# A change to a kernel

A Trainium2 kernel in raw Bass. Each change is traced through the code before it is run; then its result is given, and at the end why.

## The inputs

From the reference program:

~~~python
D_MODEL = 1024
BATCH = 1
SEQ = 256
DEPTH = 1
DEC_BATCH = 1
DEC_SEQ = 64
PAST_LEN = 128
CHUNK = 64
SSM_HEADS = 16
SSM_HEAD_DIM = 64
D_SSM = SSM_HEADS * SSM_HEAD_DIM
SSM_GROUPS = 2
D_STATE = 128
CONV_W = 4
D_CONV = D_SSM + 2 * SSM_GROUPS * D_STATE
SSD_CHUNK = CHUNK
ATT_HEADS = 8
ATT_HEAD_DIM = 64
D_ATT = ATT_HEADS * ATT_HEAD_DIM
LEFT_CHUNKS = 8
ATT_LEFT = LEFT_CHUNKS * CHUNK
BAND = ATT_LEFT + CHUNK
REL_CLIP = 128
ATT_SCALE = ATT_HEAD_DIM ** -0.5
D_MIX = D_SSM + D_ATT
D_IN_PROJ = D_SSM + D_CONV + SSM_HEADS + 3 * D_ATT
N_EXPERTS = 32
TOP_K = 4
D_FF = D_MODEL
SWIGLU_ALPHA = 1.702
SWIGLU_LIMIT = 7.0
MOE_BLOCK = 128
EPS = 1e-5
kernel_name = "hybrid_ssd_chunkattn_moe_stream_step"
_drawn_inputs = setup_inputs
def setup_inputs(seed: int = 0) -> dict:
    key = jax.random.key(seed)
    ks = jax.random.split(key, 25)
    f32 = jnp.float32
    nrm = lambda k, shape, s: jax.random.normal(k, shape, f32) * s
    att_rows = min(ATT_LEFT, PAST_LEN)
    dt0 = jnp.exp(jax.random.uniform(ks[10], (DEPTH, SSM_HEADS), f32, math.log(1e-3), math.log(1e-1)))
    return {
        'x_prompt': nrm(ks[0], (BATCH, SEQ, D_MODEL), 1.0),
        'x_sample': nrm(ks[1], (DEC_BATCH, DEC_SEQ, D_MODEL), 1.0),
        'cache_k': nrm(ks[2], (DEPTH, DEC_BATCH, att_rows, ATT_HEADS, ATT_HEAD_DIM), 1.0),
        'cache_v': nrm(ks[3], (DEPTH, DEC_BATCH, att_rows, ATT_HEADS, ATT_HEAD_DIM), 1.0),
        'state_conv': nrm(ks[4], (DEPTH, DEC_BATCH, CONV_W - 1, D_CONV), 1.0),
        'state_ssm': nrm(ks[5], (DEPTH, DEC_BATCH, SSM_HEADS, SSM_HEAD_DIM, D_STATE), 0.1),
        'norm_mix_g': 1.0 + nrm(ks[6], (DEPTH, D_MODEL), 0.02),
        'w_in': nrm(ks[7], (DEPTH, D_MODEL, D_IN_PROJ), D_MODEL ** -0.5),
        'conv_w': nrm(ks[8], (DEPTH, CONV_W, D_CONV), CONV_W ** -0.5),
        'conv_b': nrm(ks[9], (DEPTH, D_CONV), 0.02),
        'dt_bias': dt0 + jnp.log(-jnp.expm1(-dt0)),
        'a_log': jnp.log(jax.random.uniform(ks[11], (DEPTH, SSM_HEADS), f32, 1.0, 16.0)),
        'd_skip': 1.0 + nrm(ks[12], (DEPTH, SSM_HEADS), 0.1),
        'ssm_norm_g': 1.0 + nrm(ks[13], (DEPTH, D_SSM), 0.02),
        'att_norm_g': 1.0 + nrm(ks[14], (DEPTH, D_ATT), 0.02),
        'rel_bias_table': nrm(ks[15], (DEPTH, ATT_HEADS, 2 * REL_CLIP + 1), 0.1),
        'w_out': nrm(ks[16], (DEPTH, D_MIX, D_MODEL), D_MIX ** -0.5),
        'norm_ffn_g': 1.0 + nrm(ks[17], (DEPTH, D_MODEL), 0.02),
        'w_router': nrm(ks[18], (DEPTH, D_MODEL, N_EXPERTS), D_MODEL ** -0.5),
        'b_router': nrm(ks[19], (DEPTH, N_EXPERTS), 0.01),
        'w_gate_up': nrm(ks[20], (DEPTH, N_EXPERTS, D_MODEL, 2 * D_FF), D_MODEL ** -0.5),
        'b_gate_up': nrm(ks[21], (DEPTH, N_EXPERTS, 2 * D_FF), 0.02),
        'w_down': nrm(ks[22], (DEPTH, N_EXPERTS, D_FF, D_MODEL), D_FF ** -0.5),
        'b_down': nrm(ks[23], (DEPTH, N_EXPERTS, D_MODEL), 0.02),
        'norm_final_g': 1.0 + nrm(ks[24], (D_MODEL,), 0.02),
    }
def setup_inputs(seed=0):
    import zlib
    import numpy as np
    out = dict(_drawn_inputs(seed))
    spreads = {}
    factors = {'b_gate_up': 6.84, 'b_down': 7.736, 'norm_final_g': 2.837}
    for name, (base, spread) in spreads.items():
        noise = np.random.default_rng([zlib.crc32(name.encode()), seed]).standard_normal(out[name].shape)
        drawn = base * np.exp(spread * noise) if base else spread * noise
        out[name] = jnp.asarray(drawn.astype(out[name].dtype))
    for name, factor in factors.items():
        out[name] = (out[name] * factor).astype(out[name].dtype)
    return out
~~~

## The kernel

This version passes the check below. Parts that the changes do not touch are left out, as marked.

~~~python
import numpy as np
import concourse.bass as bass
from concourse import mybir
from contextlib import ExitStack
D = 1024
SP, SS = 256, 64
HEADS, P_HEAD, NSTATE, GROUPS = 16, 64, 128, 2
D_SSM = HEADS * P_HEAD
D_CONV = D_SSM + 2 * GROUPS * NSTATE
TAPS = 4
AH, AD = 8, 64
D_ATT = AH * AD
D_MIX = D_SSM + D_ATT
PAST = 128
CLIP = 128
NREL = 2 * CLIP + 1
NE, TOPK, F = 32, 4, 1024
EPS = 1e-5
ALPHA, LIMIT = 1.702, 7.0
NEG = -1.0e30
ROWS = [128, 128, 64]
NT = 3
HCOL = [0, 128, 259]
HC = 323
TCOL = [0, 128, 256]
TC = 320
KD = D // 128
CT = D_CONV // 128
XT = D_SSM // 128
MT = D_MIX // 128
SLOTS, SLOT = 6, 4096
FRONT_SLOTS = 5
CAP = 64
HALF = 512
C_Z, C_XBC, C_DT = 0, D_SSM, D_SSM + D_CONV
C_Q = C_DT + HEADS
W_IN_CHUNKS = [C_XBC, C_XBC + 512, C_XBC + 1024, C_Z, C_Z + 512, C_Q, C_Q + 512, C_Q + 1024]
N_IN, N_OUT = len(W_IN_CHUNKS), 3
FRONT = N_IN + N_OUT
GU_CHUNKS, DN_CHUNKS = 4, 2
EXPERT_SLOT = (1, 2, 3, 4, 0, 5)
N_GAIN, N_HEAD, N_LATE = 6, 6, 4
PART_ROWS = (0, 64, 96)
KEYS = ([128], [128, 128], [PAST, SS])
MAX_BLOCKS = NE + TC * TOPK // CAP
LANE_Q, LANE_K, LANE_V, LANE_STATE, LANES = 4, 10, 13, 15, 20
LANE_MIX = (9, 17)
SSD_PARTS, OUT_PARTS = 10, 16
START_IDLE = 5
def build(nc, x_prompt, x_sample, cache_k, cache_v, state_conv, state_ssm,
# ... lines 51 to 57 left out
    ALU = mybir.AluOpType
    ACT = mybir.ActivationFunctionType
    X = mybir.AxisListType.X
    ctx = ExitStack()
    with ctx:
        def sb(name, shape, dt=f32):
            return ctx.enter_context(nc.sbuf_tensor(name, shape, dt))
        def sem(name):
            return ctx.enter_context(nc.semaphore(name))
# ... lines 67 to 80 left out
        before = sb("before", [1, NE], i32)
# ... lines 82 to 86 left out
        with ExitStack() as early:
            def sb_early(name, shape):
                return early.enter_context(nc.sbuf_tensor(name, shape, f32))
# ... lines 90 to 99 left out
        def view(region, at, *dims):
            n = int(np.prod(dims))
            v = region[:, at:at + n]
            if len(dims) == 2:
                return v.rearrange("p (a b) -> p a b", b=dims[1])
            if len(dims) == 3:
                return v.rearrange("p (a b c) -> p a b c", b=dims[1], c=dims[2])
            return v
# ... lines 108 to 161 left out
        def remainder(t):
            return b_gu[:, t, :] if t < 2 else xrest[64:128]
        def middle_part(t):
            return xb[t][:, 1, :] if t < 2 else xb2[64:128, 0, :]
        def low_part(t):
            return xb[t][:, 2, :] if t < 2 else xb2[64:128, 1, :]
# ... lines 168 to 219 left out
        PS = ctx.enter_context(nc.psum_tensor("PS", [128, 8, 512], f32))
        table_d = nc.dram_tensor("bias_table_clipped", (AH, 383), f32)
# ... lines 222 to 236 left out
        def bank(b, rows=128):
            return PS[0:rows, b, :]
        def bc(ap, *shape):
            return ap.to_broadcast(list(shape))
        def slot_of(chunk):
            return chunk % FRONT_SLOTS
        def front_arrival(chunk):
            return 16 * (chunk // FRONT_SLOTS + 1)
        def expert_arrival(c):
            return 16 * (len(range(EXPERT_SLOT[c], FRONT, FRONT_SLOTS)) if EXPERT_SLOT[c] < FRONT_SLOTS else 0) + 16
        @block.sync
        def _(sp):
            def load(slot, k, src):
                sp.dma_start(ring[:, slot, :].rearrange("p (k n) -> p k n", k=k), src).then_inc(w_full[slot], 16)
            def wait_used(i):
                if i < 3:
                    sp.wait_ge(s["proj_mm"], 4 * i + 4)
                elif i < 5:
                    sp.wait_ge(s["proj_mm"], 12 + NT * (i - 2))
                elif i < N_IN:
                    sp.wait_ge(s["lane_mm"], (LANE_Q, LANE_K, LANE_V)[i - 5])
                elif i < N_IN + 2:
                    sp.wait_ge(s["out_mm"], SSD_PARTS)
                else:
                    sp.wait_ge(s["out_mm"], OUT_PARTS)
# ... lines 262 to 273 left out
            def load_expert(e, c):
                if c < GU_CHUNKS:
                    w, h, k0, k = w_gate_up[0], c // 2, 2 * (c % 2), 2
                else:
                    w, h, k0, k = w_down[0], c - GU_CHUNKS, 0, 4
                rows = w[bass.ds(e, 1)].rearrange("a (h p k) n -> p (a h) k n", h=2, p=128)
                load(EXPERT_SLOT[c], k, rows[:, h, k0:k0 + k, :])
# ... lines 281 to 313 left out
            def step(ins):
                npc[0] += 1
                ins.then_inc(s["pchain"], 1)
                pool.wait_ge(s["pchain"], npc[0])
# ... lines 318 to 336 left out
            def late(dst, src):
                pool.dma_start(dst, src).then_inc(s["late_in"], 16)
# ... lines 339 to 347 left out
            def state_out(n, dst):
                if n == 0:
                    pool.wait_ge(s["lane_ev"], LANE_STATE)
                else:
                    pool.wait_ge(s["hst_ev"], 2)
                pool.dma_start(dst[0, 0].rearrange("(c a) p n -> (a p) c n", a=2), s_out[n]).then_inc(s["sout_out"], 16)
            def residual(t):
                pool.wait_ge(s["sqrt2"], t + 1)
                if t < 2:
                    pool.wait_ge(s["lane_mm"], LANE_MIX[t])
                else:
                    pool.wait_ge(s["turn_mm"], 1)
                src = x_prompt[0, 128 * t:128 * t + 128, :] if t < 2 else x_sample[0, :, :]
                pool.dma_start(x[0:ROWS[t], t, :], src).then_inc(xres_in[t], 16)
            def bias_rows(m, arrived):
                for part in PART_ROWS:
                    pool.dma_start(b_gu[part:part + NE, m, :], b_gate_up[0][:, D * m:D * m + D]).then_inc(arrived, 16)
# ... lines 365 to 403 left out
            def step(ins):
                ac_n[0] += 1
                ins.then_inc(s["achain"], 1)
                act.wait_ge(s["achain"], ac_n[0])
            def gain(dst, src):
                act.dma_start(dst, src).then_inc(s["gain_in"], 16)
            def head(dst, src):
                act.dma_start(dst, src).then_inc(s["head_in"], 16)
# ... lines 412 to 433 left out
            def copy_rows(dst, t, cols, b, func=ACT.Copy):
                if t < 2:
                    return a.activation(dst[:, t, cols], PS[:, b, :], func)
                for q in range(2):
                    last = a.activation(dst[0:SS, t, cols.start + 256 * q:cols.start + 256 * q + 256],
                                        PS[64 * q:64 * q + 64, b, 0:256], func)
                return last
# ... lines 441 to 457 left out
            def lane():
                g[0] += 1
                act.wait_ge(s["lane_mm"], g[0])
                return lane_bank(g[0] - 1)
            def feature_out(c):
                a.activation(qk[:, c, :], PS[:, lane(), 0:HC], ACT.Copy).then_inc(s["lane_ev"], 1)
            def values_out(t):
                copy_rows(vt, t, slice(0, 512), lane()).then_inc(s["lane_ev"], 1)
            def keys_out(t):
                a.activation(kt[0:ROWS[t], t, :], PS[0:ROWS[t], lane(), :], ACT.Copy).then_inc(s["lane_ev"], 1)
            def mixed(t, k, b, at):
                return a.activation(mixS[:, k, TCOL[t]:TCOL[t] + ROWS[t]], PS[:, b, at:at + ROWS[t]], ACT.Identity,
                                    scale=gout[:, k:k + 1])
            def mixed_out(t, q):
                b = lane()
                for c in range(4):
                    last = mixed(t, 4 * q + c, b, 128 * c)
                last.then_inc(s["lane_ev"], 1)
            def state_rows(n, q, b):
                return a.activation(s_out[n][:, 4 * q:4 * q + 4, :], bank(b).rearrange("p (k n) -> p k n", k=4), ACT.Copy)
            def decays(t):
                rows = ROWS[t]
                act.wait_ge(s["gt_mm"], t + 1)
                a.activation(edec[0:rows, t, 0:32], PS[0:rows, 0, 0:32], ACT.Exp)
                a.activation(edec[:, t, 32:48], PS[:, 0, 32:48], ACT.Exp).then_inc(s["ed_ready"], 1)
            def segments_exp(i):
                rows = ROWS[i // 2]
                act.wait_ge(s["seg_mm"], i + 1)
                if i > 1:
                    act.wait_ge(s["y_mm"], i - 1)
                a.activation(ee2[i % 2][0:rows, :, 0:rows], seg_ps(PS, rows), ACT.Exp).then_inc(s["seg_exp"], 1)
            def norm_ssd(t):
                rows = ROWS[t]
                ss = stat[0:rows, 12 + 3 * t:14 + 3 * t]
                act.wait_ge(s["y_ev"], 2 * t + 2)
                for q in range(2):
                    step(a.activation(sq[0:rows], z[0:rows, t, 512 * q:512 * q + 512], ACT.Square, accum_out=ss[:, q:q + 1]))
                a.activation(ss, ss, ACT.Sqrt, scale=1.0 / 512, bias=stat[0:rows, 10:11]).then_inc(s["sqrt2"], 1)
            def norm_att(t):
                rows = ROWS[t]
                ss = stat[0:rows, 14 + 3 * t:15 + 3 * t]
                act.wait_ge(s["o_ready"], 2 * t + 2)
                step(a.activation(sq[0:rows], ot[0:rows, t, :], ACT.Square, accum_out=ss))
                a.activation(ss, ss, ACT.Sqrt, scale=1.0 / 512, bias=stat[0:rows, 10:11]).then_inc(s["sqrt5"], 1)
            def attended_out(t):
                rows = ROWS[t]
                act.wait_ge(s["att_mm"], t + 1)
                for c in range(4):
                    last = a.activation(mixA[:, c, TCOL[t]:TCOL[t] + rows], PS[:, att_turn_bank(t), 128 * c:128 * c + rows],
                                        ACT.Identity, scale=gout[:, 8 + c:9 + c])
                last.then_inc(s["mixA_ready"], 1)
            def exponents(i):
                t, rows = i // 2, ROWS[i // 2]
                nk = (128, 256, PAST + SS)[t]
                act.wait_ge(s["mx_ready"], i + 1)
                for h in range(4):
                    last = a.activation(sc[0:rows, h, 0:nk], sc[0:rows, h, 0:nk], ACT.Exp,
                                        bias=mx[0:rows, h:h + 1], accum_out=sm[0:rows, h:h + 1])
                last.then_inc(s["exp_ready"], 1)
# ... lines 517 to 577 left out
            def mean_square(t):
                rows = ROWS[t]
                act.wait_ge(s["out_ev"], (12, 14, OUT_PARTS)[t])
                step(a.activation(squares[0:rows], x[0:rows, t, :], ACT.Square, accum_out=stat[0:rows, t:t + 1]))
                a.activation(stat[0:rows, 3 + t:4 + t], stat[0:rows, t:t + 1], ACT.Sqrt,
                             scale=1.0 / D, bias=stat[0:rows, 10:11]).then_inc(s["sqrt3"], 1)
            def high_parts(t):
                act.wait_ge(s["xn_ready"], t + 1)
                a.activation(xb[t][0:ROWS[t], 0, :], xn[0:ROWS[t], t, :], ACT.Copy).then_inc(s["hi_ready"], 1)
            def middle_parts(t):
                act.wait_ge(s["rest_ready"], t + 1)
                a.activation(middle_part(t), remainder(t), ACT.Copy).then_inc(s["mid_ready"], 1)
            def normalised_rows(t):
                rows = ROWS[t]
                act.wait_ge(s["rstd_ready"], t + 1)
                a.activation(xn[0:rows, t, :], x[0:rows, t, :], ACT.Identity, scale=stat[0:rows, 6 + t:7 + t])\
                    .then_inc(s["xn_ready"], 1)
            def half_turned(t):
                rows = ROWS[t]
                act.wait_ge(s["hf_mm"], 2 * t + 2)
                a.activation(hfT[t][:, 4:8, :], PS[:, hf_banks(t)[1], :].rearrange("p (k n) -> p k n", k=4)[:, :, 0:rows],
                             ACT.Copy).then_inc(s["hf_act"], 1)
# ... lines 600 to 618 left out
            def expert_pass(b):
                act.wait_ge(s["g_ready"], b + 1)
                a.activation(sg, ug, ACT.Sigmoid, scale=ALPHA).then_inc(s["sig_ready"], 1)
                act.wait_ge(s["ct_mm"], b + 1)
                act.wait_ge(s["comb_mm"], 6 * b + 6)
                a.activation(place[:, :], PS[:, 5, 0:128 * NT], ACT.Copy).then_inc(s["c_ready"], 1)
                act.wait_ge(s["xe_mm"], b + 2)
                a.activation(xe, bank(3), ACT.Copy).then_inc(s["xe_ev"], 1)
                act.wait_ge(s["at_mm"], b + 1)
                a.activation(at.rearrange("p a b c -> p (a b c)"), bank(4), ACT.Copy).then_inc(s["at_ev"], 1)
                act.wait_ge(s["d_mm"], b + 1)
                a.activation(yy2[:, 0, :], bank(2), ACT.Copy).then_inc(s["yy_ready"], 1)
# ... lines 631 to 648 left out
            def step(ins):
                vc[0] += 1
                ins.then_inc(s["vchain"], 1)
                dve.wait_ge(s["vchain"], vc[0])
            dve.wait_ge(s["consts"], 1)
            v.memset(stat[:, 10:11], EPS).then_inc(s["eps_ready"], 1)
            def normalised(t):
                rows = ROWS[t]
                dve.wait_ge(s["ssq"], t + 1)
                step(v.reciprocal(stat[0:rows, 6 + t:7 + t], stat[0:rows, 3 + t:4 + t]))
                v.tensor_scalar(x[0:rows, t, :], x[0:rows, t, :], stat[0:rows, 6 + t:7 + t], None, ALU.mult)\
                    .then_inc(s["xnorm"], 1)
# ... lines 661 to 721 left out
            def heads(b, rows):
                return PS[0:rows, b, :].rearrange("p (h d) -> p h d", d=P_HEAD)
            def xh(i):
                return xs[0:ROWS[i // 2], i // 2, 512 * (i % 2):512 * (i % 2) + 512].rearrange("p (h d) -> p h d", d=P_HEAD)
            def segments(i):
                t, gg, rows = i // 2, i % 2, ROWS[i // 2]
                v.tensor_tensor(dau[0:rows, :, 0:rows], bc(dA[0:rows, t, 8 * gg:8 * gg + 8].unsqueeze(2), rows, 8, rows),
                                bc(upper[0:rows, 0:rows].unsqueeze(1), rows, 8, rows), ALU.mult)\
                    .then_inc(s["dau_ready"], 1)
# ... lines 731 to 752 left out
            def add_ssd(n):
                t, h, gg = (n // 4, n // 2 % 2, n % 2) if n < 8 else (2, n - 8, 0)
                if n % 4 == 0:
                    dve.wait_ge(xres_in[t], 16)
                dve.wait_ge(s["out_mm"], n + 1)
                if n:
                    dve.wait_ge(s["out_ev"], n)
                add_part(t, h, ssd_bank(n), stat[:, 12 + 3 * t + gg:13 + 3 * t + gg] if t < 2 else None)
            def add_att(n):
                t, h = n // 2, n % 2
                dve.wait_ge(s["out_mm"], SSD_PARTS + n + 1)
                dve.wait_ge(s["out_ev"], SSD_PARTS + n)
                add_part(t, h, att_bank(n), stat[:, 14 + 3 * t:15 + 3 * t])
# ... lines 766 to 830 left out
            def sums_turned(i):
                if i:
                    dve.wait_ge(s["o_ready"], i)
                step(v.reciprocal(rs[:, :], sm[:, :]))
            def attended(i):
                t, hg, rows = i // 2, i % 2, ROWS[i // 2]
                dve.wait_ge(s["pv_mm"], i + 1)
                v.tensor_tensor(ot[0:rows, t, 256 * hg:256 * hg + 256].rearrange("p (h b d) -> p b h d", b=2, d=AD),
                                PS[0:rows, 6, 0:256].rearrange("p (b h d) -> p b h d", b=2, d=AD),
                                bc(rs[0:rows, :].rearrange("p (b h) -> p b h", b=2).unsqueeze(3), rows, 2, 2, AD),
                                ALU.mult).then_inc(s["o_ready"], 1)
            def weights_turned(i):
                rows, nt = ROWS[i // 2], 8 if i > 1 else 4
                dve.wait_ge(s["pT_mm"], i + 1)
                v.tensor_copy(pT[:, 0:nt, 0:rows],
                              PS[:, 4:6, :].rearrange("p b (h n) -> p (b h) n", h=4)[:, 0:nt, 0:rows])\
                    .then_inc(s["pT_ready"], 1)
# ... lines 848 to 884 left out
            def rstd(t):
                rows = ROWS[t]
                dve.wait_ge(s["sqrt3"], t + 1)
                return v.reciprocal(stat[0:rows, 6 + t:7 + t], stat[0:rows, 3 + t:4 + t])
            def rest(t):
                dve.wait_ge(s["hi_ready"], t + 1)
                v.tensor_tensor(remainder(t), xn[0:ROWS[t], t, :], xb[t][0:ROWS[t], 0, :], ALU.subtract)\
                    .then_inc(s["rest_ready"], 1)
            def low_parts(t):
                dve.wait_ge(s["mid_ready"], t + 1)
                v.tensor_tensor(low_part(t), remainder(t), middle_part(t), ALU.subtract).then_inc(s["xb_ready"], 1)
            def turned(t):
                rows = ROWS[t]
                for h in range(2 if t == 2 else 1):
                    dve.wait_ge(s["hf_mm"], 2 * t + h + 1)
                    last = v.tensor_copy(hfT[t][:, 4 * h:4 * h + 4, :],
                                         PS[:, hf_banks(t)[h], :].rearrange("p (k n) -> p k n", k=4)[:, :, 0:rows])
                last.then_inc(s["hf_dve"], 1)
            def partial_logits(t):
                dve.wait_ge(s["lgp_mm"], t + 1)
                v.tensor_copy(lgp[t], PS[:, lgt_bank(t), 0:ROWS[t]]).then_inc(s["pl_ready"], 1)
            def logits_max(t):
                rows = ROWS[t]
                dve.wait_ge(s["lgt_mm"], t + 1)
                step(v.scalar_tensor_tensor(lg[0:rows, t, :], PS[0:rows, lgt_bank(t), 256:256 + NE], stat[0:rows, 6 + t:7 + t],
                                            brt[0:rows, :], ALU.mult, ALU.add))
                step(v.max(m8[:, t, :], lg[:, t, :]))
            def top_four(t):
                rows = ROWS[t]
                step(v.max_index(i8[:, t, :], m8[:, t, :], lg[:, t, :]))
                step(v.tensor_tensor(eq[:, t, :, :], bc(iota[:, 0:NE].unsqueeze(1), 128, TOPK, NE),
                                     bc(i8[:, t, 0:TOPK].unsqueeze(2), 128, TOPK, NE), ALU.is_equal))
                for at0 in range(0, 128, rows):
                    last = v.tensor_reduce(chosen[at0:at0 + rows, t, :], eq[0:rows, t, :, :].rearrange("p k e -> p e k"),
                                           axis=X, op=ALU.add)
                last.then_inc(s["chosen_ready"], 1)
            def positions(t0, t1, found):
                step(v.tensor_tensor(pg[:, :, t0:t1].rearrange("p e t -> p t e"), found.rearrange("p (t e) -> p t e", e=NE),
                                     chosen[:, t0:t1, :], ALU.mult))
# ... lines 924 to 960 left out
            def positions_of(b, e):
                v.tensor_copy(pcur[:, :], pg[:, bass.ds(e, 1), 0:NT].rearrange("p a n -> p (a n)"))\
                    .then_inc(s["pcur_ready"], 1)
                dve.wait_ge(s["pcur_ready"], b + 1)
            def one_hot(dst, t, j):
                return v.tensor_scalar(dst[:, t, :].rearrange("p (a n) -> p a n", a=2),
                                       bc(rank[:, bass.ds(j * CAP, CAP)].unsqueeze(1), 128, 2, CAP),
                                       pcur[:, t:t + 1], None, ALU.is_equal)
            def first_one_hots(j):
                for t in range(NT):
                    one_hot(pm32, t, j).then_inc(s["first_ready"], 1)
            def one_hots(j):
                for t in range(NT):
                    one_hot(pm, t, j).then_inc(s["p_ready"], 1)
            def selector(e):
                v.tensor_copy(sel[:, :], bc(row_of[:, bass.ds(e, 1)], 128, CAP)).then_inc(s["sel_ready"], 1)
            def gathered(b):
                dve.wait_ge(s["xt_mm"], b + 1)
                v.tensor_tensor(xt, bank(3).rearrange("p (c h n) -> p c h n", c=4, h=2),
                                bc(gffn4[:, :, :].rearrange("p h c -> p c h").unsqueeze(3), 128, 4, 2, CAP),
                                ALU.mult).then_inc(s["xt_ev"], 1)
            def accumulate(n, t):
                rows = ROWS[t]
                for h in range(2):
                    dve.wait_ge(s["comb_mm"], n + 2 * t + h + 1)
                    xx = x[0:rows, t, 512 * h:512 * h + 512]
                    v.scalar_tensor_tensor(xx, PS[0:rows, out_banks(t)[h], :], gprev[0:rows, t:t + 1], xx, ALU.mult, ALU.add)\
                        .then_inc(s["o_ev"], 1)
# ... lines 989 to 1103 left out
        def _(pe):
            mm = nc.tensor.matmul
            def tr(out, in_):
                k = in_.shape[0]
                return nc.tensor.transpose(out, in_, ident[0:k, 0:k])
            pe.wait_ge(s["consts"], 1)
            for i in range(6):
# ... lines 1111 to 1118 left out
                last.then_inc(s["hT_mm"], 1)
            def idle_products(b, n):
                for _ in range(n):
                    mm(PS[:, b, 384:512], ident[:, :], ident[:, :], start=True, stop=True)
# ... lines 1123 to 1126 left out
            pe.wait_ge(s["par_ready"], 1)
            idle_products(7, START_IDLE)
            pe.wait_ge(s["hT_ready"], 6)
            n = [0]
            def group(emit):
                if n[0] >= 4:
                    pe.wait_ge(s["proj_ev"], n[0] - 3)
                last = emit(n[0] % 4)
                last.then_inc(s["proj_mm"], 1)
                n[0] += 1
            def chunk(i):
                pe.wait_ge(w_full[slot_of(i)], front_arrival(i))
                return ring[:, slot_of(i), :].rearrange("p (k n) -> p k n", k=KD)
            def features(w, m):
                def emit(b):
                    for k in range(KD):
                        last = mm(PS[:, b, 0:HC], w[:, k, 128 * m:128 * m + 128], hT[:, k, :],
                                  start=(k == 0), stop=(k == KD - 1))
                    return last
                return emit
            def rows_by(b, t, lhs, rhs, first, end):
                if t < 2:
                    return mm(PS[:, b, :], lhs, rhs, start=first, stop=end)
                for q in range(2):
                    last = mm(PS[64 * q:64 * q + 64, b, 0:256], lhs, rhs[:, 256 * q:256 * q + 256],
                              start=first, stop=end)
                return last
            def tokens(w, t):
                def emit(b):
                    for k in range(KD):
                        last = rows_by(b, t, hT[:, k, HCOL[t]:HCOL[t] + ROWS[t]], w[:, k, :], k == 0, k == KD - 1)
                    return last
                return emit
            def dt_rows(t):
                for k in range(KD):
                    last = mm(PS[0:ROWS[t], 4, 16 * t:16 * t + 16], hT[:, k, HCOL[t]:HCOL[t] + ROWS[t]], wdt[:, k, :],
                              start=(k == 0), stop=(k == KD - 1))
                return last
# ... lines 1165 to 1216 left out
            def lane():
                if g[0] >= 2:
                    pe.wait_ge(s["lane_ev"], g[0] - 1)
                g[0] += 1
                return lane_bank(g[0] - 1)
            def feature_lane(w, m):
                features(w, m)(lane()).then_inc(s["lane_mm"], 1)
            def value_lane(w, t):
                tokens(w, t)(lane()).then_inc(s["lane_mm"], 1)
            def key_lane(t):
                b = lane()
                for q in range(4):
                    last = tr(PS[0:ROWS[t], b, 128 * q:128 * q + 128], qk[:, 4 + q, HCOL[t]:HCOL[t] + ROWS[t]])
                last.then_inc(s["lane_mm"], 1)
            def mixed_lane(t, q):
                pe.wait_ge(s["y_ev"], 2 * t + 2)
                b = lane()
                for c in range(4):
                    last = tr(PS[:, b, 128 * c:128 * c + 128], z[:, t, 512 * q + 128 * c:512 * q + 128 * c + 128])
                last.then_inc(s["lane_mm"], 1)
            def state_lane(q):
                pe.wait_ge(s["yb_free"], 4)
                b = lane()
                for c in range(4):
                    last = tr(PS[:, b, 128 * c:128 * c + 128], hst[:, 512 * q + 128 * c:512 * q + 128 * c + 128])
                last.then_inc(s["lane_mm"], 1)
            def sums(t):
                rows, hc = ROWS[t], slice(HCOL[t], HCOL[t] + ROWS[t])
                if t:
                    pe.wait_ge(s["ed_ready"], t)
                    pe.wait_ge(s["gm_ready"], t)
                mm(PS[0:rows, 0, 0:16], upper[0:rows, 0:rows], dA[0:rows, t, :], start=True, stop=True)
                mm(PS[0:rows, 0, 16:32], lower[0:rows, 0:rows], dA[0:rows, t, :], start=True, stop=True)
                mm(PS[:, 0, 32:48], ones[0:rows, :], dA[0:rows, t, :], start=True, stop=True)
                for q in range(2):
                    last = mm(PS[0:rows, 0, 64 + 128 * q:64 + 128 * q + rows], conv[:, XT + q, hc],
                              conv[:, XT + 2 + q, hc], start=True, stop=True)
                last.then_inc(s["gt_mm"], 1)
            def segment_sums(i):
                rows = ROWS[i // 2]
                pe.wait_ge(s["dau_ready"], i + 1)
                if i % 2 == 0:
                    sums(i // 2)
                if i:
                    pe.wait_ge(s["seg_exp"], i)
                for q in range(2):
                    last = mm(PS[0:rows, 2 + q, 0:4 * rows], lower[0:rows, 0:rows], dau[0:rows, 4 * q:4 * q + 4, 0:rows],
                              start=True, stop=True)
                last.then_inc(s["seg_mm"], 1)
# ... lines 1266 to 1280 left out
            def w_out_rows(j):
                return ring[:, slot_of(N_IN + j), :].rearrange("p (k n) -> p k n", k=4)
# ... lines 1283 to 1289 left out
                if n == 0:
                    pe.wait_ge(s["gm_ready"], 3)
                    pe.wait_ge(s["ed_ready"], 3)
                if n < 2:
                    pe.wait_ge(w_full[slot_of(N_IN + n)], front_arrival(N_IN + n))
                if n:
                    pe.wait_ge(s["out_ev"], n)
                groups = (gg,) if t < 2 else (0, 1)
                for j in groups:
                    for c in range(4):
                        last = rows_by(ssd_bank(n), t, mixS[:, 4 * j + c, TCOL[t]:TCOL[t] + ROWS[t]],
                                       w_out_rows(j)[:, c, 512 * h:512 * h + 512],
                                       j == groups[0] and c == 0, j == groups[-1] and c == 3)
                last.then_inc(s["out_mm"], 1)
            pe.wait_ge(s["cso_ready"], 3)
            wq, wk, wv = chunk(5), None, None
            feature_lane(wq, 0)
            pe.wait_ge(s["proj_ev"], CT + 2 * NT)
            segment_sums(0)
            feature_lane(wq, 1)
            segment_sums(1)
            feature_lane(wq, 2)
            chunk_outputs(0)
            feature_lane(wq, 3)
            segment_sums(2)
            wk = chunk(6)
            feature_lane(wk, 0)
            chunk_outputs(1)
            feature_lane(wk, 1)
            segment_sums(3)
            feature_lane(wk, 2)
            mixed_lane(0, 0)
            mixed_lane(0, 1)
            chunk_outputs(2)
            feature_lane(wk, 3)
            segment_sums(4)
            wv = chunk(7)
            value_lane(wv, 0)
            chunk_outputs(3)
            value_lane(wv, 1)
            segment_sums(5)
            value_lane(wv, 2)
            state_lane(0)
            state_lane(1)
            chunk_outputs(4)
            mixed_lane(1, 0)
            mixed_lane(1, 1)
            ssd_part(0)
            key_lane(0)
            ssd_part(1)
            chunk_outputs(5)
            key_lane(1)
            key_lane(2)
            def scores(i):
                t, hg, rows = i // 2, i % 2, ROWS[i // 2]
                if i >= 2:
                    pe.wait_ge(s["mx_ready"], i - 1)
                for h in range(4):
                    head = head_of(hg, h)
                    par = slice(64 * (head % 2), 64 * (head % 2) + 64)
                    q_ = qk[par, head // 2, HCOL[t]:HCOL[t] + rows]
                    o = PS[0:rows, 2 * (i % 2) + h // 2, :]
                    at0 = 256 * (h % 2)
                    if t < 2:
                        nk = 128 * (t + 1)
                        last = mm(o[:, at0:at0 + nk], q_, qk[par, 4 + head // 2, 0:nk], start=True, stop=True)
                    else:
                        mm(o[:, at0:at0 + PAST], q_, ckT[par, head // 2, :], start=True, stop=True)
                        last = mm(o[:, at0 + PAST:at0 + PAST + SS], q_,
                                  qk[par, 4 + head // 2, HCOL[2]:HCOL[2] + SS], start=True, stop=True)
                last.then_inc(s["qk_mm"], 1)
            def turn_weights(i):
                t, rows = i // 2, ROWS[i // 2]
                pe.wait_ge(s["exp_ready"], i + 1)
                if i:
                    pe.wait_ge(s["pT_ready"], i)
                keys = KEYS[t]
                for h in range(4):
                    for kk, nk in enumerate(keys):
                        c = len(keys) * h + kk
                        last = tr(PS[0:nk, 4 + c // 4, 128 * (c % 4):128 * (c % 4) + rows],
                                  sc[0:rows, h, 128 * kk:128 * kk + nk])
                last.then_inc(s["pT_mm"], 1)
            def weigh_values(i):
                t, hg, rows = i // 2, i % 2, ROWS[i // 2]
                pe.wait_ge(s["pT_ready"], i + 1)
                if i:
                    pe.wait_ge(s["o_ready"], i)
                keys = KEYS[t]
                for h in range(4):
                    head = head_of(hg, h)
                    for kk, nk in enumerate(keys):
                        c = len(keys) * h + kk
                        if t == 2:
                            vals = (cv[:, :], vt[0:SS, 2, :])[kk]
                        else:
                            vals = vt[:, kk, :]
                        last = mm(PS[0:rows, 6, 64 * h:64 * h + 64], pT[0:nk, c, 0:rows],
                                  vals[:, 64 * head:64 * head + 64], start=(kk == 0), stop=(kk == len(keys) - 1))
                last.then_inc(s["pv_mm"], 1)
            def turn_attended(t):
                rows = ROWS[t]
                pe.wait_ge(s["o_ready"], (3, 4, 6)[t])
                for c in range(4):
                    last = tr(PS[:, att_turn_bank(t), 128 * c:128 * c + rows], ot[0:rows, t, 128 * c:128 * c + 128])
                last.then_inc(s["att_mm"], 1)
            def att_part(n):
                t, h = n // 2, n % 2
                b = att_bank(n)
                if h == 0:
                    pe.wait_ge(s["mixA_ready"], t + 1)
                if n < 3:
                    pe.wait_ge(s["out_ev"], SSD_PARTS + n)
                if n == 0:
                    pe.wait_ge(w_full[slot_of(N_IN + 2)], front_arrival(N_IN + 2))
                w = w_out_rows(2)
                for c in range(4):
                    lhs, rhs = mixA[:, c, TCOL[t]:TCOL[t] + ROWS[t]], w[:, c, 512 * h:512 * h + 512]
                    if t < 2:
                        last = mm(bank(b), lhs, rhs, start=(c == 0), stop=(c == 3))
                    else:
                        for q in range(2):
                            last = mm(PS[64 * q:64 * q + 64, b, 0:256], lhs, rhs[:, 256 * q:256 * q + 256],
                                      start=(c == 0), stop=(c == 3))
                last.then_inc(s["out_mm"], 1)
            def turn_rows(t):
                rows = ROWS[t]
                pe.wait_ge(s["out_ev"], (12, 14, OUT_PARTS)[t])
                for h in range(2):
                    for c in range(4):
                        last = tr(PS[:, hf_banks(t)[h], 128 * c:128 * c + rows],
                                  x[0:rows, t, 512 * h + 128 * c:512 * h + 128 * c + 128])
                    last.then_inc(s["hf_mm"], 1)
            def partial_logits(t):
                pe.wait_ge(s["hf_dve"], t + 1)
                if t < 2:
                    pe.wait_ge(s["hf_act"], t + 1)
                for j in range(2):
                    for q in range(4):
                        last = mm(PS[32 * q:32 * q + NE, lgt_bank(t), 0:ROWS[t]], wr[:, 2 * q + j, :], hfT[t][:, 2 * q + j, :],
                                  start=(j == 0), stop=(j == 1))
                last.then_inc(s["lgp_mm"], 1)
            def logits(t):
                pe.wait_ge(s["pl_ready"], t + 1)
                mm(PS[0:ROWS[t], lgt_bank(t), 256:256 + NE], lgp[t], stack[:, :], start=True, stop=True).then_inc(s["lgt_mm"], 1)
            pe.wait_ge(s["lane_ev"], LANES)
            pe.wait_ge(s["out_ev"], 2)
            scores(0)
            ssd_part(2)
            pe.wait_ge(s["yb_free"], 6)
            for q in range(2):
                for c in range(4):
                    last = tr(PS[:, 4 + q, 128 * c:128 * c + 128], hst_s[:, 512 * q + 128 * c:512 * q + 128 * c + 128])
                last.then_inc(s["hst_mm"], 1)
            pe.wait_ge(s["seg_exp"], 6)
            scores(1)
            ssd_part(3)
            pe.wait_ge(s["hst_ev"], 2)
            turn_weights(0)
            ssd_part(4)
            weigh_values(0)
            scores(2)
            ssd_part(5)
            turn_weights(1)
            pe.wait_ge(s["mixn"], 2)
            pe.wait_ge(s["o_ready"], 1)
            for k in range(8):
                last = tr(PS[:, 6, 64 * k:64 * k + 64], z[0:SS, 2, 128 * k:128 * k + 128])
            last.then_inc(s["turn_mm"], 1)
            ssd_part(6)
            pe.wait_ge(s["mixS_ready"], 1)
            weigh_values(1)
            scores(3)
            ssd_part(7)
            turn_weights(2)
            ssd_part(8)
            weigh_values(2)
            scores(4)
            turn_attended(0)
            ssd_part(9)
            turn_weights(3)
            att_part(0)
            weigh_values(3)
            scores(5)
            att_part(1)
            turn_weights(4)
            turn_attended(1)
            weigh_values(4)
            att_part(2)
            turn_weights(5)
            turn_rows(0)
            weigh_values(5)
            partial_logits(0)
            turn_attended(2)
            att_part(3)
            pe.wait_ge(s["out_ev"], 13)
            att_part(4)
            logits(0)
            turn_rows(1)
            att_part(5)
            partial_logits(1)
            pe.wait_ge(s["chosen_ready"], 1)
            mm(PS[:, 6, 0:NE], upper[:, :], chosen[:, 0, :], start=True, stop=True)
            mm(PS[:, 6, NE:2 * NE], ones[:, :], chosen[:, 0, :], start=True, stop=False)
            turn_rows(2)
            logits(1)
            partial_logits(2)
            logits(2)
            idle_products(1, 2)
            pe.wait_ge(s["chosen_ready"], 2)
            mm(PS[:, 6, NE:2 * NE], upper[:, :], chosen[:, 1, :], start=False, stop=True).then_inc(s["pos_mm"], 1)
            pe.wait_ge(s["chosen01_ready"], 1)
            mm(PS[:, 5, 0:NE], ones[:, :], chosen01, start=True, stop=False)
            mm(PS[:, 2, 0:NE], ones[:, :], chosen01, start=True, stop=False)
            idle_products(1, 4)
            pe.wait_ge(s["chosen_ready"], 3)
            for at0 in (0, SS):
                mm(PS[at0:at0 + SS, 5, 0:NE], upper[0:SS, 0:SS], chosen[0:SS, 2, :], start=False, stop=True)
            mm(PS[:, 2, 0:NE], ones[0:SS, :], chosen[0:SS, 2, :], start=False, stop=True).then_inc(s["pos_mm"], 1)
            def gather_first(b):
                pe.wait_ge(s["first_ready"], 3 * b + 3)
                for t in range(NT):
                    for h in range(2):
                        last = mm(PS[64 * h:64 * h + 64, 3, :], pm32[0:ROWS[t], t, 64 * h:64 * h + 64],
                                  xn[0:ROWS[t], t, 512 * h:512 * h + 512], start=(t == 0), stop=(t == NT - 1))
                last.then_inc(s["xe_mm"], 1)
            def gather(b):
                pe.wait_ge(s["p_ready"], 3 * b + 3)
                pe.wait_ge(s["xb_ready"], NT)
                for t in range(NT):
                    for part in range(3 if t < 2 else 2):
                        for h in range(2):
                            last = mm(PS[64 * h:64 * h + 64, 3, :], pm[:, t, 64 * h:64 * h + 64],
                                      xb[t][:, part, 512 * h:512 * h + 512], start=(t == 0 and part == 0),
                                      stop=(t == NT - 1 and part == 1))
                last.then_inc(s["xe_mm"], 1)
            def turn(b):
                pe.wait_ge(s["xe_ev"], b + 1)
                for c in range(4):
                    last = tr(PS[:, 3, 128 * c:128 * c + 128], every_fourth(xe, c))
                last.then_inc(s["xt_mm"], 1)
            def places(b):
                if isinstance(b, int):
                    pe.wait_ge(s["p_ready"], 3 * b + 3)
                for t in range(NT):
                    last = mm(PS[:, 5, 128 * t:128 * t + 128], pm[:, t, :], identb[:, :], start=True, stop=True)
                last.then_inc(s["ct_mm"], 1)
            def combine(b, t):
                if t == 0:
                    if isinstance(b, int):
                        pe.wait_ge(s["route_ready"], 1)
                    pe.wait_ge(s["yy_ready"], b + 2)
                    pe.wait_ge(s["yyl_ready"], b + 2)
                    pe.wait_ge(s["c_ready"], b + 2)
                if t != 1:
                    pe.wait_ge(s["o_ev"], 6 * (b + 1) + t + 2)
                for part in range(2):
                    for h in range(2):
                        half = slice(64 * h, 64 * h + 64)
                        last = mm(PS[:, out_banks(t)[h], :], place[half, 128 * t:128 * t + 128], yy2[half, part, :],
                                  start=(part == 0), stop=(part == 1))
                        if part:
                            last.then_inc(s["comb_mm"], 1)
            def gates_turned():
                pe.wait_ge(s["gates_ready"], 1)
                for t in range(NT):
                    last = tr(PS[:, 4, TCOL[t]:TCOL[t] + ROWS[t]], gates4[0:ROWS[t], t, :, :].rearrange("p a e -> p (a e)"))
                last.then_inc(s["gates_mm"], 1)
            def tables_turned():
                pe.wait_ge(s["bej_ready"], 1)
                for c in range(3):
                    last = tr(PS[0:1, 3, 128 * c:128 * c + 128], bej[:, c:c + 1])
                last.then_inc(s["bej_mm"], 1)
            def expert_pass(b, n, outputs, beside=None):
                pe.wait_ge(s["xt_ev"], b + 1)
                pe.wait_ge(s["sel_ready"], b + 1)
                for m in range(2):
                    for h in range(2):
                        mm(PS[64 * h:64 * h + 64, m, :], sel[:, :], b_gu3[:, D * m + 512 * h:D * m + 512 * h + 512],
                           start=True, stop=False)
                for c in range(GU_CHUNKS):
                    if beside and c == 1:
                        tables_turned()
                    if beside and c == 2:
                        gates_turned()
                        places(0)
                    if c == outputs:
                        combine(b - 1, 0)
                        combine(b - 1, 1)
                    pe.wait_ge(w_full[EXPERT_SLOT[c]], expert_arrival(c) + 16 * n)
                    w = ring[:, EXPERT_SLOT[c], :].rearrange("p (k n) -> p k n", k=2)
                    def gate_up(kk, m):
                        k = 2 * c + kk
                        for h in range(2):
                            last = mm(PS[64 * h:64 * h + 64, m, :], xt[:, k % 4, k // 4, :],
                                      w[:, kk, D * m + 512 * h:D * m + 512 * h + 512],
                                      start=False, stop=(k == KD - 1))
                        return last
                    if c < GU_CHUNKS - 1:
                        for kk in range(2):
                            for m in range(2):
                                last = gate_up(kk, m)
                        last.then_inc(s[("gs_used", "gs_used1", "gs_used2")[c]], 1)
                    else:
                        for kk in range(2):
                            last = gate_up(kk, 0)
                        last.then_inc(s["gate_mm"], 1)
                        combine(b - 1, 2)
                        for kk in range(2):
                            last = gate_up(kk, 1)
                        last.then_inc(s["gu_mm"], 1)
                if beside:
                    gather_first(1)
                else:
                    gather(b + 1)
                pe.wait_ge(s["act_ready"], b + 1)
                pe.wait_ge(s["at_ev"], b + 1)
                for c in range(4):
                    last = tr(PS[:, 4, 128 * c:128 * c + 128], every_fourth(ac, c))
                last.then_inc(s["at_mm"], 1)
                pe.wait_ge(s["c_ready"], b + 2)
                places(b + 1)
                turn(b + 1)
                pe.wait_ge(s["at_ev"], b + 2)
                for c in range(DN_CHUNKS):
                    i = GU_CHUNKS + c
                    pe.wait_ge(w_full[EXPERT_SLOT[i]], expert_arrival(i) + 16 * n)
                    w = ring[:, EXPERT_SLOT[i], :].rearrange("p (k n) -> p k n", k=4)
                    for kk in range(4):
                        for h in range(2):
                            last = mm(PS[64 * h:64 * h + 64, 2, :], at[:, kk, c, :],
                                      w[:, kk, 512 * h:512 * h + 512], start=(c == 0 and kk == 0),
                                      stop=(c == 1 and kk == 3))
                    last.then_inc(s[("ds_used", "d_mm")[c]], 1)
            idle_products(1, 5)
            pe.wait_ge(s["xn_ready"], NT)
            gather_first(0)
            idle_products(1, 2)
            turn(0)
            idle_products(1, 2)
            pe.wait_ge(s["turns_ready"], 1)
            mm(PS[:, 2, 64:66 + 2 * NE], ones[0:NE, :], at_turn[0:NE].rearrange("p a e -> p (a e)"),
               start=True, stop=True).then_inc(s["turns_mm"], 1)
            pe.wait_ge(s["brow_ready"], 2)
            expert_pass(0, 0, outputs=3, beside=True)
            pe.wait_ge(s["zeros_ready"], 1)
            total = pe.value_load(blocks[0:1, 0:1], min_val=NE, max_val=MAX_BLOCKS)
            with pe.Fori(1, total) as b:
                expert_pass(b, pe.value_load(turn_of[0:1, bass.ds(b, 1)], min_val=0, max_val=NE - 1), outputs=1)
            for t in range(NT):
                combine(total - 1, t)
def head_of(group, n):
    return 4 * group + 2 * (n % 2) + n // 2
def backwards(v, at, n):
    return v[:, :, at:at - n:-1] if at >= n else v[:, :, at::-1]
def every_fourth(v, c):
    return v.rearrange("p (n k) -> p n k", k=4)[:, :, c]
def lane_bank(n):
    return (7, 1)[n % 2]
def att_bank(n):
    return (7, 7, 7, 0, 7, 1)[n]
def lgt_bank(t):
    return (4, 0, 7)[t]
def out_banks(t):
    return ((6, 7), (2, 4), (6, 7))[t]
def ssd_bank(n):
    return 0 if n < 2 else 7
def att_turn_bank(t):
    return (6, 1, 1)[t]
def hf_banks(t):
    return ((2, 3), (5, 6), (2, 3))[t]
def seg_ps(PS, rows):
    v = PS[0:rows, 2:4, 0:4 * rows]
    return v.rearrange("p b (h n) -> p b h n", n=rows)
_INS = ['x_prompt', 'x_sample', 'cache_k', 'cache_v', 'state_conv', 'state_ssm',
        'norm_mix_g', 'w_in', 'conv_w', 'conv_b', 'dt_bias', 'a_log', 'd_skip', 'ssm_norm_g',
        'att_norm_g', 'rel_bias_table', 'w_out', 'norm_ffn_g', 'w_router', 'b_router',
        'w_gate_up', 'b_gate_up', 'w_down', 'b_down', 'norm_final_g']
_OUTS = [(1, SP, D), (1, SS, D), (1, 1, SP, AH, AD), (1, 1, SP, AH, AD), (1, 1, TAPS - 1, D_CONV),
         (1, 1, HEADS, P_HEAD, NSTATE), (1, 1, SS, AH, AD), (1, 1, SS, AH, AD), (1, 1, TAPS - 1, D_CONV),
         (1, 1, HEADS, P_HEAD, NSTATE)]
def kernel(**inputs):
    import numpy as _np
    import concourse.bacc as _bacc
    from concourse import mybir as _mybir
    from concourse.bass_utils import run_bass_kernel_spmd as _run
    nc = _bacc.Bacc("TRN2", target_bir_lowering=False, num_devices=1)
    arrays, args = {}, []
    for name in _INS:
        a = _np.ascontiguousarray(inputs[name])
        arrays[f"in_{name}_dram"] = a
        args.append(nc.dram_tensor(f"in_{name}_dram", a.shape, _mybir.dt.from_np(a.dtype), kind="ExternalInput").ap())
    for i, shape in enumerate(_OUTS):
        args.append(nc.dram_tensor(f"out_{i}_dram", shape, _mybir.dt.float32, kind="ExternalOutput").ap())
    build(nc, *args)
    r = _run(nc, [arrays], core_ids=[0])
    return tuple(r.results[0][f"out_{i}_dram"] for i in range(len(_OUTS)))
~~~

## The check

Each version is built for the chip and then run in the instruction-level simulator with its race detector on. The run must end, and the outputs must be finite and agree with the reference within bounds. A version can fail by a data race, a semaphore race, a deadlock, NaN or inf, wrong values, a read of memory that it has not written, or a refusal by the build. The simulator fills memory that was never written with NaN and refuses most reads of bytes that still belong to an earlier tile.

## Change 1, to the kernel above

~~~diff
--- before.py
+++ after.py
@@ -1487,13 +1487,16 @@
             logits(0)
             turn_rows(1)
             att_part(5)
+            idle_products(3, 1)
             partial_logits(1)
             pe.wait_ge(s["chosen_ready"], 1)
             mm(PS[:, 6, 0:NE], upper[:, :], chosen[:, 0, :], start=True, stop=True)
             mm(PS[:, 6, NE:2 * NE], ones[:, :], chosen[:, 0, :], start=True, stop=False)
             turn_rows(2)
             logits(1)
+            idle_products(4, 2)
             partial_logits(2)
+            idle_products(4, 2)
             logits(2)
             idle_products(1, 2)
             pe.wait_ge(s["chosen_ready"], 2)
~~~

### Trace

1. The diff has three hunks of additions on the TensorE queue.
 - `idle_products(3, 1)` between `att_part(5)` and `partial_logits(1)`: one product into PSUM bank 3, columns 384:512, 128 partitions.
 - `idle_products(4, 2)` between `logits(1)` and `partial_logits(2)`: two products into bank 4, the same columns.
 - `idle_products(4, 2)` between `partial_logits(2)` and `logits(2)`: bank 4 again.
 No semaphore, wait or SBUF buffer is added.

2. The helper is `mm(PS[:, b, 384:512], ident[:, :], ident[:, :], start=True, stop=True)`. The operands are K=128, M=128, N=128, and the output is 512 bytes of one fp32 bank. `ident` is read by PE after `pe.wait_ge(s["consts"], 1)` and by the earlier `idle_products(7, START_IDLE)`, so its contents exist. The shape is legal.

3. First insertion, bank 3. Who last used it? `scores(5)` writes banks `2 * (5 % 2) + h // 2` = 2 and 3. The softmax body is left out, but `turn_weights(5)` waits `exp_ready` for 6. `exponents(5)` reaches that only after `mx_ready` 6. Then `turn_rows(0)` writes `hf_banks(0)` = (2, 3), covering columns 0:512 of bank 3.

4. Can ScalarE still be reading bank 3 when the idle product writes? `half_turned(0)` reads `PS[:, hf_banks(t)[1], :]` = bank 3, columns up to 511, and its activation itself carries `hf_act` 1. PE executes `partial_logits(0)` earlier, and for t=0 that has `pe.wait_ge(s["hf_act"], t + 1)`, value 1. The read has therefore completed. `turned(0)` reads bank 2 only, under `hf_dve` 1, also waited.

5. Does the idle product destroy something still needed in bank 3? Its turned rows have been copied to `hfT[0]`. The next printed writer is `turn_rows(2)`, `hf_banks(2)` = (2, 3), writing columns 128c to 128c+64. `turned(2)` reads `[:, :, 0:64]` only after `hf_mm` 5 and 6. In columns 384:448 the transpose overwrites the idle values later in PE program order, and the Trainium skill says matmuls start and complete in program order. Columns 448:512 are not read. Between the two lie `partial_logits(1)` in bank 0 and the counts in bank 6, none in bank 3.

6. Around this point `turn_rows(1)` has banks 5 and 6 in flight to VectorE and ScalarE, and `att_part(5)` has bank 1. Bank 3 is different from all of these, so no bank collision arises with those readers.

7. Second insertion, bank 4. `turn_weights(5)` wrote banks 4:6, and `weights_turned(5)` read them. `weigh_values(5)` waits `pT_ready` 6. Next `partial_logits(0)` writes bank 4, columns 0:128. VectorE copies it to `lgp[0]` with `pl_ready` 1, waited by `logits(0)`.

8. `logits(0)` writes bank 4 columns 256:288, and `logits_max(0)` reads them on VectorE. Disjoint columns would not save a concurrent access, since the collision rule is by bank and quadrant. Is that read ordered? It is wrapped in `step(...)`, so VectorE waits for its completion. `v.max`, `v.max_index`, `eq` and the reduction that raises `chosen_ready` follow from its result. PE has `pe.wait_ge(s["chosen_ready"], 1)` before `turn_rows(2)` and before `logits(1)`, hence before the insertion. The read is closed.

9. Do the still-open readers touch bank 4? `logits_max(1)` reads `lgt_bank(1)` = 0. `turned(2)` reads banks 2 and 3. `partial_logits(2)` and `logits(2)` use bank 7. Bank 4 is idle at both the second and third insertions.

10. Could `start=True` break an accumulation group? The Trainium skill says it clears written-bits for the whole bank on the written quadrants. The group open here is in bank 6: `mm(PS[:, 6, NE:2 * NE], ... start=True, stop=False)`, finished after `chosen_ready` 2. Groups in banks 5 and 2 open only after `chosen01_ready`. None is in bank 3 or 4, so their bits survive.

11. Later bank 4 users are `gates_turned` at c=2 of the first expert pass, then `combine(-1, 1)` with `out_banks(1)` = (2, 4), whose part 0 has `start=True`, and then `at` turning. Each starts afresh. `gather_first(0)` in bank 3 starts with `start=(t == 0)`. No later sum inherits idle data.

12. Deadlock and counting: the idle products neither wait nor increment, so `lgp_mm`, `lgt_mm`, `hf_mm` and `pos_mm` keep their values. PE only runs slightly later. `add_part` and the softmax body are not shown in full; no printed line puts a bank 3 or 4 access of theirs in this window.

13. Nothing found leads to a failure. The riskiest new access is the write to bank 4 against `logits_max(0)`, closed by `pe.wait_ge(s["chosen_ready"], 1)`; bank 3 is closed by the `hf_act` wait in `partial_logits(0)`. The forecast is that the version passes.

Verdict before the run: it passes the check (chance of passing: 95 in 100).

### Result

The version passed the check. It also gave the right result on a Trainium2 chip.

## Why change 1 passed

A near version failed with a data race:

~~~text
PsumBankConflict: PSUM bank conflict (core 0): PE WRITE(PS) and the earlier DVE READ(PS) both use PSUM bank 4, partitions 0-31, and nothing orders them: the earlier instruction is DVE instruction #235 and engine PE is only synchronized with DVE instructions through #231.
[cut]
~~~

From that version to this one:

~~~diff
--- before.py
+++ after.py
@@ -1488,5 +1488,5 @@
             turn_rows(1)
             att_part(5)
-            idle_products(4, 1)
+            idle_products(3, 1)
             partial_logits(1)
             pe.wait_ge(s["chosen_ready"], 1)
~~~

The bank chosen for the product before `partial_logits(1)` is where this could most easily have broken. The near version used bank 4 there. Its message names a PE write and an unordered DVE read, #235, in bank 4, partitions 0-31. That read is likely the one in `logits_max(0)`, since `lgt_bank(0)` is 4: PE's `pl_ready` wait covers only the earlier copy to `lgp[0]`, and `pe.wait_ge(s["chosen_ready"], 1)` stands after the insertion.

This version writes bank 3 at that point. Its last printed readout is `half_turned(0)`, and PE has already passed `pe.wait_ge(s["hf_act"], t + 1)` with t = 0 inside `partial_logits(0)`. `turn_rows(2)` refills the bank's needed columns later.

The four products in bank 4 stand after the `chosen_ready` wait. `logits_max(0)` wraps its PSUM read in `step(...)`, and `top_four(0)` depends on its result, so that read is complete. No open sum lies in bank 3 or 4, so `start=True` clears no bits that are still needed.

The deciding rule, from the Trainium skill's PSUM page and the message, is that two engines' accesses to one bank and quadrant must be ordered, even at disjoint columns.

The trace in hindsight. Step 8 decided it: it found that the `logits_max(0)` read of bank 4 is closed by the wait for `chosen_ready` 1. Step 4 gives the matching reason for bank 3. The near version's message bears out step 8; it says nothing of bank 3, where the evidence for step 4 is that this version passed.

Step 1 is false in "The diff has three hunks of additions": the diff has one hunk, with three added lines.

Step 3 rested on the left-out softmax body for the link from `scores(5)` to `mx_ready` 6, and step 12 on the absence of a printed conflicting line in left-out bodies. The simulator pass reports no conflict there, and the chip run gave the right result.

To carry over. When filler matmuls are inserted into a TensorE stream, find the last VectorE or ScalarE access of the chosen PSUM bank and check that a wait covering its completion stands before the insertion, not a few lines after it. Check also that no accumulation group is open in that bank, because the filler uses `start=True`.
